# A change to a kernel

A Trainium2 kernel in raw Bass. Each change is traced through the code before it is run; then its result is given, and at the end why.

## The inputs

From the reference program:

~~~python
D_MODEL = 1024
BATCH = 1
SEQ = 512
DEPTH = 2
SSM_GROUP = 16
N_GROUPS = D_MODEL // SSM_GROUP
SSM_STATE = 64
N_HEADS = 16
HEAD_DIM = D_MODEL // N_HEADS
ATTN_DIM = N_HEADS * HEAD_DIM
D_FF = 4 * D_MODEL
Q_BLOCK = 128
N_A_LAYERS = DEPTH // 2
N_B_LAYERS = DEPTH - N_A_LAYERS
RMS_EPS = 1e-6
DT_MIN = 1e-3
DT_MAX = 1e-1
DEPTH_2 = 1
MEM_LEN = 256
DIFF_HEADS = 8
DIFF_HEAD_DIM = 64
DIFF_V_DIM = 2 * DIFF_HEAD_DIM
DIFF_QK_WIDTH = DIFF_HEADS * 2 * DIFF_HEAD_DIM
DIFF_WIDTH = DIFF_HEADS * DIFF_V_DIM
CONV_WIDTH = D_MODEL
CONV_K = 3
MEM_HEADS = 4
MEM_HEAD_DIM = 256
MEM_WIDTH = MEM_HEADS * MEM_HEAD_DIM
N_BRANCH = 3
D_FF_2 = 4 * D_MODEL
NORM_EPS = 1e-6
MASK_VALUE = -1e30
SPLIT_SIZES = (DIFF_QK_WIDTH, DIFF_QK_WIDTH, DIFF_WIDTH, 3 * CONV_WIDTH, MEM_WIDTH, N_BRANCH * D_MODEL)
SPLIT_POINTS = tuple(int(v) for v in np.cumsum(SPLIT_SIZES)[:-1])
PROJ_WIDTH = int(sum(SPLIT_SIZES))
_drawn_inputs = setup_inputs
def setup_inputs(seed=0):
    out = dict(first_inputs(seed))
    for name, value in second_inputs(seed + 1).items():
        if name != "x":
            out[name + "_2"] = value
    return out
def setup_inputs(seed=0):
    import zlib
    import numpy as np
    out = dict(_drawn_inputs(seed))
    spreads = {}
    factors = {'ssm_a_re': 64.0,
     'norm_mem_g_2': 8.0,
     'q_norm_g_2': 6.577,
     'k_norm_g_2': 6.163,
     'lam_k1_2': 2.997,
     'lam_q2_2': 24.141,
     'lam_k2_2': 64.0,
     'subln_g_2': 11.855,
     'mq_norm_g_2': 8.0,
     'mk_norm_g_2': 8.0,
     'norm_mlp_g_2': 3.802}
    for name, (base, spread) in spreads.items():
        noise = np.random.default_rng([zlib.crc32(name.encode()), seed]).standard_normal(out[name].shape)
        drawn = base * np.exp(spread * noise) if base else spread * noise
        out[name] = __import__('jax').numpy.asarray(drawn.astype(out[name].dtype))
    for name, factor in factors.items():
        out[name] = (out[name] * factor).astype(out[name].dtype)
    return out
~~~

## The kernel

This version passes the check below. Parts that the changes do not touch are left out, as marked.

~~~python
import math
from contextlib import ExitStack, contextmanager
import numpy as np
import concourse.bass as bass
from concourse import mybir
F32 = mybir.dt.float32
F32R = mybir.dt.float32r
ACT = mybir.ActivationFunctionType
ALU = mybir.AluOpType
AX = mybir.AxisListType
P = 128
D = 1024
L = 512
KC = D // P
TB = L // P
DFF = 4 * D
QUARTERS = DFF // D
EPS = 1e-6
G = 64
GC = 16
NS = 64
# ... lines 22 to 27 stand in the diff
MH = 4
ML = 256
MB = ML // P
STAGES = [("glu", 16)]
for _m in ("mlp1", "mlp2", "mlp3"):
    if _m == "mlp2":
        STAGES += [("fox_f", 1), ("fox_qkv", 24), ("fox_o", 8)]
    if _m == "mlp3":
# ... lines 36 to 38 left out
               (_m + ".up3", 8), (_m + ".down2", 8), (_m + ".down3", 8)]
FIRST, COUNT, NSLAB = {}, dict(STAGES), 0
for _n, _c in STAGES:
    FIRST[_n] = NSLAB
    NSLAB += _c
RAW = 4
VECS = ["mlp0", "mix1", "kv", "mlp1", "final", "mix_2", "memg", "mlp_2", "cw0", "cw1", "cw2", "bg0", "bg1", "bg2"]
COLS = ["bf", "qg", "kg", "sub", "mq0", "mq1", "mk0", "mk1", "sgn"]
E_OFF = [P * n * (n + 1) // 2 for n in range(TB)]
PERS = [D, 256, 128]
LAM_INIT = 0.8 - 0.6 * math.exp(-0.3 * 0)
STOP = None
class Slab:
    def __init__(self, at, idx, it, body):
        self.at, self.idx, self.it, self.body = at, idx, it, body
    def done(self, d=0):
        n = self.at + d + 1
        return n if self.it is None else self.it * self.body + n
    def raw_full(self, d=0):
        n = 16 * ((self.at + d) // RAW + 1)
        return n if self.it is None else self.it * (16 * self.body // RAW) + n
    def chunk(self, per=1):
        n = self.idx // per
        return n if self.it is None else self.it * (self.body // per) + n
class Counts:
    def __init__(self):
        self.n, self.it, self.per = {}, None, {}
    def up(self, sem, by=1):
        self.n[sem] = self.n.get(sem, 0) + by
        return self.now(sem)
    def now(self, sem, d=0):
        n = self.n.get(sem, 0) + d
        return n if self.it is None or not self.per.get(sem) else self.it * self.per[sem] + n
def loop(eng, cnt, times, per):
    before = {s: cnt.n.get(s, 0) for s in per}
    with eng.Fori(0, times) as it:
        cnt.it, cnt.per = it, per
        yield it
        cnt.it, cnt.per = None, {}
        for s, k in per.items():
            assert cnt.n.get(s, 0) - before[s] == k, (s, cnt.n.get(s, 0) - before[s], k)
            cnt.n[s] = before[s] + k * times
def slabs(eng, cnt, name, per, body=4, peel=0):
    first, count = FIRST[name], COUNT[name]
    if first + count == NSLAB:
        peel = count // body
    for s in range(peel * body):
        yield Slab(first + s, s, None, 0)
    turns = count // body - peel
    if count % body or turns < 2:
        for s in range(peel * body, count):
            yield Slab(first + s, s, None, 0)
        return
    for it in loop(eng, cnt, turns, per):
        for s in range(body):
            yield Slab(first + peel * body + s, peel * body + s, it, body)
def two_blocks(nc, a):
    ctx = ExitStack()
    base = 16512
    KB = 1024
    def at(name, off, shape, dt=F32):
        return nc.alloc_sbuf_tensor_at(name, [P] + list(shape), dt, offset=base + off)
    R = at("resid", 0, [KC, L])
    raw = at("w_raw", 16 * KB, [RAW, D])
    WH = at("w_hi", 32 * KB, [2, D], F32R)
    WL = at("w_lo", 40 * KB, [2, D], F32R)
    M = at("merged", 48 * KB, [KC, L])
# ... lines 106 to 108 left out
    QH, QL = at("q_hi", P3 * KB, [KC, L], F32R), at("q_lo", (P3 + 16) * KB, [KC, L], F32R)
# ... lines 110 to 125 left out
    M_E = at("mem_e", (P2 + 8) * KB, [TB, ML])
    M_PH, M_PL = at("mem_ph", (P2 + 16) * KB, [MB, L], F32R), at("mem_pl", (P2 + 20) * KB, [MB, L], F32R)
    MKH, MKL = at("mk_hi", P4 * KB, [KC, ML], F32R), at("mk_lo", (P4 + 8) * KB, [KC, ML], F32R)
    MVH, MVL = at("mv_hi", (P4 + 16) * KB, [MB, D], F32R), at("mv_lo", (P4 + 24) * KB, [MB, D], F32R)
    so = 48 * KB
    def ss(name, nbytes, shape, dt=F32):
        nonlocal so
        so += nbytes
        assert so <= 192 * KB, so
        return at(name, so - nbytes, shape, dt)
    U = ss("ssm_u", G * NK * 4, [G, NK])
    V = ss("ssm_v", G * NK * 4, [G, NK])
# ... lines 138 to 149 stand in the diff
    TC = ss("tmp_c", GB * (CH + 1) * GC * 4, [GB, CH + 1, GC])
    TW = ss("tmp_w", GB * P * 4, [GB, CH, GC])
    LR, LI = at("lam_re", soT, [CH + 1, G]), at("lam_im", soT + 2304, [CH + 1, G])
    LT = at("lam_t", soT + 4608, [4, G])
    ZB = at("z_b", P1 * KB, [KC, L])
    so = 192 * KB
    lim = 229344 - base
    def sm(name, shape, dt=F32):
# ... lines 158 to 164 left out
    T, T2, SQ, ACC, PSQ = (sm(n, [L]) for n in ("t", "t2", "sq", "acc", "psq"))
    VAL = at("val", (P2 + 28) * KB, [L])
    ident = sm("ident", [P])
# ... lines 168 to 171 left out
    VECT, COLT = sm("vecs", [len(VECS), KC]), sm("cols", [len(COLS)])
    vec = {n: VECT[:, i, :] for i, n in enumerate(VECS)}
    col = {n: COLT[:, i:i + 1] for i, n in enumerate(COLS)}
    lamv = at("lam_v", 62 * KB, [4 * HD])
    mx, sums, rs = sm("mx", [2, TB]), sm("sums", [2, TB]), sm("rs", [2, TB])
    lam2, nlam, epsc = sm("lam2", [2]), sm("nlam", [1]), sm("epsc", [len(PERS)])
    MBUF = (T, VAL, at("val2", (P2 + 24) * KB, [L]), at("val3", (P2 + 30) * KB, [L]))
# ... lines 179 to 185 stand in the diff
        return ctx.enter_context(nc.psum_tensor(name, [P, 512], F32))
    with ctx:
        LIN = [pb("lin0"), pb("lin1")]
        SC = [pb("sc0"), pb("sc1"), pb("sc2"), LIN[1]]
        CS = [SC[0][:, 0:P], SC[2][:, 0:2 * P], SC[0][:, P:L], SC[1][:]]
        BANKS = ((3,), (2, 0), (1,))
        TR = [pb("tr0"), pb("tr1"), pb("tr2")]
        AUX = TR[2]
        def sem(name):
            return ctx.enter_context(nc.semaphore(name))
        s_raw = [sem(f"raw_full{i}") for i in range(RAW)]
        s_hi, s_lo = sem("w_hi_done"), sem("w_lo_done")
        s_used, s_evac = sem("slab_used"), sem("slab_evac")
        s_x, s_hid = sem("x_ready"), sem("hid_ready")
        s_t, s_h = sem("t_ready"), sem("h_ready")
        s_step, s_astep, s_pstep = sem("dve_step"), sem("act_step"), sem("pool_step")
        s_in = [sem(f"in{i}") for i in range(6)]
        s_out = sem("out_written")
        s_ss, s_ms, s_v, s_rt = sem("sumsq_ready"), sem("meansq_ready"), sem("var_ready"), sem("root_ready")
        s_sig, s_sq, s_tp = sem("sig_ready"), sem("square_ready"), sem("transposed")
        s_const = sem("consts_ready")
# ... lines 207 to 216 stand in the diff
        s_ln = sem("ln_ready")
        maskf = SQ[:, 0:P]
        SA_TK = PSQ[:, P:2 * P]
        block = ctx.enter_context(nc.Block())
        def done(*stages):
            return STOP in stages
        @block.sync
        def _(sp):
            def load(slot, slab, full):
                sp.dma_start(raw[:, slot, :], a["w"][bass.ds(slab, 1), :, :].rearrange("a p n -> (a p) n")).then_inc(full, 16)
# ... lines 227 to 230 left out
            with sp.Fori(1, turns) as it:
                for s in range(RAW):
                    sp.wait_ge(s_lo, it * RAW + (s + 1 - RAW))
# ... lines 234 to 237 left out
            if STOP is None:
                for n in range(KC):
                    sp.wait_ge(s_evac, NSLAB - KC + n + 1)
                    sp.dma_start(a["out"][:, n, :], R[:, n, :]).then_inc(s_out, 16)
                sp.wait_ge(s_out, 16 * KC)
            else:
                sp.wait_ge(s_xdone, 1)
                src = {"mrg1": M, "mrg2": M, "mrg3": M}.get(STOP, R)
                sp.dma_start(a["out"], src[:]).then_inc(s_out, 16)
                sp.wait_ge(s_out, 16)
# ... lines 248 to 260 stand in the diff
                    nc.tensor.matmul(out, WH[:, b, w], xh[:, k, 0:cols], start=(k == 0), stop=False)
                    nc.tensor.matmul(out, WH[:, b, w], xl[:, k, 0:cols], start=False, stop=False)
                    last = nc.tensor.matmul(out, WL[:, b, w], xh[:, k, 0:cols], start=False, stop=(k == KC - 1))
                last.then_inc(s_used, 1)
            def mean_square(cols=L, wait=True):
                pe.wait_ge(s_ss, c.up(s_ss))
                nc.tensor.matmul(AUX[:, 0:cols], onesd[:], ACC[:, 0:cols], start=True, stop=True).then_inc(s_ms, 1)
            def stage(name, xh, xl, cols=L, body=4, peel=0):
# ... lines 269 to 288 stand in the diff
                last.then_inc(s_wtt, 1)
                pe.wait_ge(s_wi, c.up(s_wi, 2))
                for g in range(GB):
# ... lines 292 to 305 stand in the diff
                    pe.wait_ge(s_ysum, g // 8 - 1)
                last = nc.tensor.matmul(SC[(g // 8) % 2][:, (g % 8) * NK:(g % 8 + 1) * NK],
                                        CL[:, g, 1:CH + 1, :].rearrange("p j c -> p (j c)"),
# ... lines 309 to 316 stand in the diff
                mean_square()
                hid0 = c.now(s_hid)
                buf = [(AH, AL), (QH, QL)]
                for part in ("up0", "up1", "down0", "up2", "down1", "up3", "down2", "down3"):
                    q = int(part[-1])
                    if part[:-1] == "up":
                        stage(f"{name}.{part}", XH, XL)
# ... lines 324 to 329 left out
            def to_keys(name, xh, xl, cols=L, blocks=TB):
                def turn(t, x_seen):
                    pe.wait_ge(s_x, x_seen)
                    for b in range(blocks):
                        last = nc.tensor.transpose(TR[0][:, b * P:(b + 1) * P], t[:, b * P:(b + 1) * P], ident[:])
                    last.then_inc(s_tp, 1)
                before = None
                for sl in slabs(pe, c, name, {s_x: 4}, peel=1):
                    def mid():
# ... lines 339 to 350 left out
            def causal_scores(qh, ql, kh, kl, rows, extra):
                for qb in (q for bank in BANKS for q in bank):
# ... lines 353 to 361 left out
                    last = nc.tensor.matmul(CS[qb][:, qb * P:n], identr[:], maskr[:], start=False, stop=True)
                    if qb != 2:
                        last.then_inc(s_sc, 1)
            def causal_transposes(E):
                for qb in (q for bank in BANKS for q in bank):
                    off = E_OFF[qb]
                    pe.wait_ge(s_p, c.up(s_p))
                    for kb in range(qb + 1):
                        bank, o, _ = prob_place(kb)
                        o += (qb - kb) * P
                        last = nc.tensor.transpose(TR[bank][:, o:o + P], E[:, off:off + P], ident[:])
                        off += P
                last.then_inc(s_tp, 1)
            def causal_values(out, vh, vl, ph, pl, cols):
                for kb in range(TB):
                    _, _, o = prob_place(kb)
                    n = L - kb * P
                    s = slice(o, o + n)
                    dst = out[:, kb * P:L]
                    nc.tensor.matmul(dst, vh[:, kb, cols], ph[:, s], start=(kb == 0), stop=False)
                    nc.tensor.matmul(dst, vh[:, kb, cols], pl[:, s], start=False, stop=False)
                    last = nc.tensor.matmul(dst, vl[:, kb, cols], ph[:, s], start=False, stop=(kb == TB - 1))
                last.then_inc(s_o, 1)
# ... lines 385 to 389 left out
            def values_turn():
                for b in range(TB):
                    last = nc.tensor.transpose(TR[1][:, b * P:(b + 1) * P], T2[:, b * P:(b + 1) * P], ident[:])
                last.then_inc(s_tp, 1)
# ... lines 394 to 491 left out
            def mem_scores(h):
                for qb in range(TB):
                    out = SC[qb][:, 0:ML]
                    q = slice(qb * P, (qb + 1) * P)
                    for j in range(2):
# ... lines 497 to 499 left out
                        last = nc.tensor.matmul(out, QL[:, ch, q], MKH[:, ch, :], start=False, stop=(j == 1))
                    last.then_inc(s_sc, 1)
            mem_scores(0)
            for h in range(MH):
# ... lines 504 to 508 left out
                for qb in range(TB):
                    pe.wait_ge(s_p, c.up(s_p))
                    for kb in range(MB):
                        last = nc.tensor.transpose(TR[kb][:, qb * P:(qb + 1) * P], M_E[:, qb, kb * P:(kb + 1) * P], ident[:])
                last.then_inc(s_tp, 1)
                pe.wait_ge(s_pl, c.up(s_pl))
                if h >= 1:
                    pe.wait_ge(s_x, c.now(s_x, 2 * h))
                for j in range(2):
                    cols = slice((2 * h + j) * P, (2 * h + j + 1) * P)
                    for kb in range(MB):
                        nc.tensor.matmul((LIN[0], TR[2])[j][:], MVH[:, kb, cols], M_PH[:, kb, :], start=(kb == 0), stop=False)
                        nc.tensor.matmul((LIN[0], TR[2])[j][:], MVH[:, kb, cols], M_PL[:, kb, :], start=False, stop=False)
                        last = nc.tensor.matmul((LIN[0], TR[2])[j][:], MVL[:, kb, cols], M_PH[:, kb, :], start=False, stop=(kb == MB - 1))
                    last.then_inc(s_o, 1)
# ... lines 524 to 530 left out
        def _(act):
            c = Counts()
            def split_hi(sl):
# ... lines 534 to 538 left out
                nc.scalar.activation(WH[:, b, :], raw[:, r, :], ACT.Copy).then_inc(s_hi, 1)
            def f32(ap):
                return ap.bitcast(F32)
            def hi(dst, src, scale=1.0):
                nc.scalar.activation(dst, src, ACT.Copy, scale=scale).then_inc(s_h, 1)
            def root(y, ms, per=D):
                act.wait_ge(s_ms, c.up(s_ms))
                nc.scalar.activation(y, ms, ACT.Ln, bias=epsc[:, PERS.index(per):PERS.index(per) + 1]).then_inc(s_ln, 1)
# ... lines 547 to 558 stand in the diff
            act.wait_ge(s_v, c.up(s_v))
# ... lines 560 to 597 stand in the diff
            def gain(name, n):
                v = vec[name]
                return v[:, bass.ds(n, 1)] if not isinstance(n, int) else v[:, n:n + 1]
            act.wait_ge(s_in[2], 32)
            for sl in slabs(act, c, "glu", {s_t: 2}, peel=1):
                split_hi(sl)
                if sl.idx % 2:
                    n = sl.chunk(2)
                    act.wait_ge(s_used, sl.done())
                    nc.scalar.activation(SQ[:].rearrange("p (k j) -> p j k", j=CH),
                                         LIN[sl.at % 2][:].rearrange("p (j k) -> p j k", j=CH), ACT.Sigmoid).then_inc(s_sig, 1)
# ... lines 609 to 641 left out
            for q in range(4):
                for r, (dst, src) in enumerate(((FQ, FPH), (FQ, FPL), (FK, FNH), (FK, FNL))):
                    act.dma_start(dst[32 * q + r:32 * q + r + 1, :, :].bitcast(F32), src[q:HEADS:4, :].bitcast(F32)).then_inc(s_frow, 16)
# ... lines 645 to 650 left out
            def causal_hi(dst):
                act.wait_ge(s_tp, c.up(s_tp))
                for bank, n in ((0, L), (1, L), (2, 2 * P)):
                    nc.scalar.activation(dst[:, bank * L:bank * L + n], TR[bank][:, 0:n], ACT.Copy).then_inc(s_ph, 1)
            def fox_out(par, ch):
                rows = slice(HD * par, HD * par + HD)
                act.wait_ge(s_o, c.up(s_o))
                nc.scalar.activation(row(QH[rows], ch), TR[0][rows, :], ACT.Copy).then_inc(s_oh, 1)
# ... lines 659 to 729 left out
            for h in range(DH):
# ... lines 731 to 743 left out
                nc.scalar.activation(T[:], TR[0][:], ACT.Copy).then_inc(s_oh, 1)
                nc.scalar.activation(SQ[:], TR[0][:], ACT.Square).then_inc(s_sq, 1)
                root(ACC[:], AUX[:], 2 * HD)
            dif_out(DH - 1)
            def mixed(name, b, last=False):
                for sl in slabs(act, c, name, {s_mg: 2}):
                    split_hi(sl)
                    if sl.idx % 2:
                        act.wait_ge(s_evac, sl.done())
                        nc.scalar.activation(SQ[:], T[:], ACT.Sigmoid, bias=gain(b, sl.chunk(2))).then_inc(s_sig, 1)
                        merged = c.up(s_mg)
                        if last:
                            act.wait_ge(s_mg, merged)
# ... lines 757 to 775 left out
            def mem_head(n, more):
                act.wait_ge(s_tp, c.up(s_tp))
                for kb in range(MB):
                    nc.scalar.activation(M_PH[:, kb, :], TR[kb][:], ACT.Copy).then_inc(s_ph, 1)
                if more:
                    mem_exps()
                for j in range(2):
                    act.wait_ge(s_o, c.up(s_o))
                    nc.scalar.activation(row(QH, n * 2 + j), (LIN[0], TR[2])[j][:], ACT.Copy).then_inc(s_oh, 1)
# ... lines 785 to 793 left out
        def _(dve):
            c = Counts()
            TT, STT, TS = nc.vector.tensor_tensor, nc.vector.scalar_tensor_tensor, nc.vector.tensor_scalar
            def after(ins):
                ins.then_inc(s_step, 1)
                dve.wait_ge(s_step, c.up(s_step))
            def f32(ap):
                return ap.bitcast(F32)
            def split_lo(sl):
# ... lines 803 to 805 left out
                TT(WL[:, b, :], raw[:, r, :], f32(WH[:, b, :]), ALU.subtract).then_inc(s_lo, 1)
            def lo(dst, src, h, ready, scale=1.0):
                dve.wait_ge(s_h, c.up(s_h))
                STT(out=dst, in0=src, scalar=scale, in1=f32(h), op0=ALU.mult, op1=ALU.subtract).then_inc(ready, 1)
# ... lines 810 to 812 left out
            def gain(name, n):
                v = vec[name]
                return v[:, bass.ds(n, 1)] if not isinstance(n, int) else v[:, n:n + 1]
            def split_read():
                dve.wait_ge(s_x, c.now(s_x))
            def inv_root(y, ms, t, eps=EPS):
                dve.wait_ge(s_rt, c.up(s_rt))
                after(STT(out=t, in0=y, scalar=-0.5, in1=y, op0=ALU.mult, op1=ALU.mult))
                after(STT(out=t, in0=ms, scalar=eps, in1=t, op0=ALU.add, op1=ALU.mult))
# ... lines 822 to 828 stand in the diff
            TT(SA["zr"], SA["are"], SA["dt"], ALU.mult).then_inc(s_v, 1)
            dve.wait_ge(s_const, 1)
            after(TT(SA["th"], SA["aim"], SA["dt"], ALU.mult))
            MAGIC = 1.5 * 2.0 ** 23
            after(TS(SA["n"], SA["th"], 1.0 / (2 * math.pi), MAGIC, ALU.mult, ALU.add))
            after(TS(SA["n"], SA["n"], -MAGIC, None, ALU.add))
            for part in TWO_PI:
# ... lines 836 to 841 left out
            TS(SA["th"], SA["th"], PI, -PI, ALU.min, ALU.max).then_inc(s_v, 1)
            inv_root(SA["rms"], AUX[:, 0:NK], SA["root"])
            after(TT(U[:], U[:], SA["rms"].unsqueeze(1).to_broadcast([P, G, NK]), ALU.mult))
            TT(U[:], U[:], SA["gain"].unsqueeze(2).to_broadcast([P, G, NK]), ALU.mult).then_inc(s_u, 1)
# ... lines 846 to 862 left out
            top, bot = slice(0, NS), slice(NS, P)
# ... lines 864 to 867 left out
            nc.vector.tensor_copy(SA["wr"], LR[:, CH, :])
            nc.vector.tensor_copy(SA["wi"][bot], LI[bot, CH, :])
            after(TS(SA["wi"][top], LI[top, CH, :], -1.0, None, ALU.mult))
            dve.wait_ge(s_in[2], 32)
# ... lines 872 to 876 left out
            after(TS(A_["num"], LR[:, 1, :], -1.0, None, ALU.add))
            after(TT(A_["t0"], A_["num"], A_["are"], ALU.mult))
            after(TT(A_["t1"], LI[:, 1, :], A_["aim"], ALU.mult))
            after(TT(A_["fr"], A_["t0"], A_["t1"], ALU.add))
            after(TT(A_["t0"], LI[:, 1, :], A_["are"], ALU.mult))
            after(TT(A_["t1"], A_["num"], A_["aim"], ALU.mult))
            after(TT(A_["fi"], A_["t0"], A_["t1"], ALU.subtract))
# ... lines 884 to 938 stand in the diff
                TT(ys, ys, SC[b % 2][:], ALU.add).then_inc(s_ysum, 1)
            for s in (-2, -1):
                split_lo(Slab(s, 0, None, 0))
            for k in range(KC):
                lo(QL[:, k, :], ZB[:, k, :], QH[:, k, :], s_x)
            dve.wait_ge(s_in[1], 16)
            for sl in slabs(dve, c, "glu", {s_sig: 2, s_t: 2, s_h: 2, s_x: 2}, peel=1):
                if sl.idx % 2 == 0:
                    dve.wait_ge(s_used, sl.done())
                    nc.vector.tensor_copy(VAL[:].rearrange("p (k j) -> p j k", j=CH),
                                          LIN[sl.at % 2][:].rearrange("p (j k) -> p j k", j=CH)).then_inc(s_evac, 1)
                    split_lo(sl)
                else:
# ... lines 952 to 954 left out
                    TT(T[:], VAL[:], SQ[:], ALU.mult).then_inc(s_evac, 1)
                    dve.wait_ge(s_evac, sl.done())
                    TT(row(R, n), row(R, n), T[:], ALU.add).then_inc(s_t, 1)
# ... lines 958 to 960 left out
            if done("glu"):
                dve.sem_inc(s_xdone, 1)
                return
            def mlp(name, next_gain):
                inv_rms(RB[:], AUX[:])
                hid = ((AH, AL), (QH, QL))
                for part in ("up0", "up1", "down0", "up2", "down1", "up3", "down2", "down3"):
                    q = int(part[-1])
                    up = part[:-1] == "up"
                    last = q == QUARTERS - 1
                    for sl in slabs(dve, c, f"{name}.{part}", {s_t: 4, s_h: 4, s_hid: 4} if up else {s_h: 4 * len(next_gain), s_x: 4 * len(next_gain)} if last else {}):
                        dve.wait_ge(s_used, sl.done())
                        n = sl.chunk()
                        if up:
                            TT(T[:], LIN[sl.at % 2][:], RB[:], ALU.mult).then_inc(s_evac, 1)
                            dve.wait_ge(s_evac, sl.done())
                            STT(out=T2[:], in0=T[:], scalar=0.0, in1=T[:], op0=ALU.max, op1=ALU.mult).then_inc(s_t, 1)
# ... lines 978 to 981 left out
                        else:
                            dve.wait_ge(s_evac, sl.done(-1))
                            TT(row(R, n), row(R, n), LIN[sl.at % 2][:], ALU.add).then_inc(s_evac, 1)
# ... lines 985 to 991 left out
            if done("mlp1"):
                dve.sem_inc(s_xdone, 1)
                return
            def keys(name, rb, h, l, cols=L, blocks=TB):
                for sl in slabs(dve, c, name, {s_h: 4, s_x: 4}):
                    dve.wait_ge(s_used, sl.done())
                    TT((T, T2)[sl.idx % 2][:, 0:cols], LIN[sl.at % 2][:, 0:cols], rb, ALU.mult).then_inc(s_evac, 1)
# ... lines 999 to 1009 left out
            STT(out=FS[hd, :], in0=FZ[hd, :], scalar=-1.0, in1=FZ[hd, :], op0=ALU.mult, op1=ALU.max).then_inc(s_v, 1)
            dve.wait_ge(s_rt, c.up(s_rt))
            TS(FT[hd, :], FT[hd, :], 1.0, None, ALU.add).then_inc(s_v, 1)
# ... lines 1013 to 1192 left out
            def mixed(name, first=False, last=False):
# ... lines 1194 to 1198 left out
                for sl in slabs(dve, c, name, per, peel=int(first)):
# ... lines 1200 to 1218 left out
                    if last:
                        dve.wait_ge(s_mg, merged)
                        lo(row(KL, n), row(M, n), row(KH, n), s_x)
            mixed("dif_o", first=True)
            dve.wait_ge(s_mg, c.now(s_mg))
            if done("mrg1"):
                after(nc.vector.memset(T[:, 0:1], 0.0))
                dve.sem_inc(s_xdone, 1)
                return
            mixed("conv_o")
            if done("mrg2"):
                after(nc.vector.memset(T[:, 0:1], 0.0))
                dve.sem_inc(s_xdone, 1)
# ... lines 1232 to 1243 left out
            def mem_head(n, more):
# ... lines 1245 to 1254 left out
                for j in range(2):
                    dve.wait_ge(s_oh, c.up(s_oh))
                    TT(row(QL, n * 2 + j), (LIN[0], TR[2])[j][:], f32(row(QH, n * 2 + j)), ALU.subtract).then_inc(s_x, 1)
# ... lines 1258 to 1263 left out
            if done("mrg3"):
                dve.sem_inc(s_xdone, 1)
# ... lines 1266 to 1269 left out
        def _(pool):
            c = Counts()
            g_ = nc.gpsimd
            def after(ins):
                ins.then_inc(s_pstep, 1)
                pool.wait_ge(s_pstep, c.up(s_pstep))
# ... lines 1276 to 1287 left out
            after(g_.tensor_copy(identr[:], ident[:]))
            for i in range(P // HD):
                after(g_.memset(bo64[i * HD:(i + 1) * HD, i * HD:(i + 1) * HD], 1.0 / HD))
            b16 = bo16.rearrange("p (b c) -> p b c", c=GC)
            after(g_.memset(bo16, 1.0 / D))
            after(g_.affine_select(out=b16, in_=b16, compare_op=ALU.is_ge, fill=0.0, base=0,
                                   pattern=[[-GC, CH], [0, GC]], channel_multiplier=1))
# ... lines 1295 to 1309 stand in the diff
                else:
                    after(g_.tensor_tensor(PSQ[:, 0:cols], src, src, ALU.mult))
                    after(g_.tensor_tensor(ACC[:, 0:cols], ACC[:, 0:cols], PSQ[:, 0:cols], ALU.add))
            for n in range(KC):
                pool.wait_ge(s_t, c.up(s_t))
                square_sum(R[:, n, :], n)
            pool.sem_inc(s_ss, 1)
            if done("glu"): return
            def residual_squares(stage):
                for n in range(KC):
                    pool.wait_ge(s_evac, FIRST[stage] + n + 1)
                    square_sum(R[:, n, :], n)
                pool.sem_inc(s_ss, 1)
# ... lines 1323 to 1326 left out
            pool.sem_inc(s_rows, 1)
# ... lines 1328 to 1335 left out
            pool.sem_inc(s_ss, 1)
# ... lines 1337 to 1340 left out
            pool.sem_inc(s_ss, 1)
# ... lines 1342 to 1345 left out
def kernel(**inputs):
# ... lines 1347 to 1355 left out
        up, down = cols(w1), [cols(w2[q * D:(q + 1) * D]) for q in range(QUARTERS)]
        ups = [up[q * KC:(q + 1) * KC] for q in range(QUARTERS)]
        return [ups[0], ups[1], down[0], ups[2], down[1], ups[3], down[2], down[3]]
    glu = cols(x["ssm_w_glu"][0])
# ... lines 1360 to 1393 left out
    skip = np.zeros((P, G), np.float32)
# ... lines 1395 to 1398 left out
    x_a = xs.reshape(NK, CH, G, GC)[:, ::-1].transpose(1, 3, 2, 0).reshape(P, G, NK)
    lamv = np.concatenate([x[n][0] for n in ("lam_q1_2", "lam_k1_2", "lam_q2_2", "lam_k2_2")])
    arrays = dict(
        w=w, x_a=x_a, x_b=xs.T.reshape(KC, P, L).transpose(1, 0, 2), ssm_s=ssm_s,
        b_re=twice(x["ssm_b_re"][0]), b_im=twice(x["ssm_b_im"][0]),
        c_re=twice(x["ssm_c_re"][0].transpose(0, 2, 1)), c_im=twice(x["ssm_c_im"][0].transpose(0, 2, 1)),
# ... lines 1405 to 1414 left out
~~~

## The check

Each version is built for the chip and then run in the instruction-level simulator with its race detector on. The run must end, and the outputs must be finite and agree with the reference within bounds. A version can fail by a data race, a semaphore race, a deadlock, NaN or inf, wrong values, a read of memory that it has not written, or a refusal by the build. The simulator fills memory that was never written with NaN and refuses most reads of bytes that still belong to an earlier tile.

## Change 1, to the kernel above

~~~diff
--- before.py
+++ after.py
@@ -22,6 +22,9 @@
 CH = P // GC
 NK = L // CH
 GB = 8
+BATCHES = G // GB
+SB = 8
+SI = NK // SB
 HEADS = 16
 HD = 64
 DH = 8
@@ -138,12 +141,14 @@
     Y = ss("ssm_y", G * NK * 4, [G, NK])
     S = ss("ssm_s", G * NK * 4, [G, NK])
     soS = so - G * NK * 4
-    Bre, Bim, Cre, Cim = (at(n, soS + i * G * GC * 4, [G, GC]) for i, n in enumerate(("b_re", "b_im", "c_re", "c_im")))
+    Bre, Bim = (at(n, soS + i * G * GC * 4, [G, GC]) for i, n in enumerate(("b_re", "b_im")))
+    Cre, Cim, B0, DK = (at(n, i * G * GC * 4, [G, GC]) for i, n in enumerate(("c_re", "c_im", "b_0", "d_diag")))
     CL = ss("ssm_cl", G * (CH + 1) * GC * 4, [G, CH + 1, GC])
-    WT = ss("ssm_wt", GB * P * 4, [GB, CH, GC])
-    WI = ss("ssm_wi", GB * P * 4, [GB, P])
-    MT = ss("ssm_mt", GB * P * 4, [GB, P])
-    KP = ss("ssm_kp", GB * (2 * CH - 1) * GC * 4, [GB, 2 * CH - 1, GC])
+    WT = at("ssm_wt", 32 * KB, [GB, CH, GC])
+    WI = at("ssm_wi", 36 * KB, [GB, P])
+    MT = at("ssm_mt", 40 * KB, [2, GB, P])
+    SE, ST1, ST2, ST3 = (at(n, (32 + 2 * i) * KB, [G, SB]) for i, n in enumerate(("scan_e", "scan_1", "scan_2", "scan_3")))
+    KP = ss("ssm_kp", 2 * GB * (2 * CH - 1) * GC * 4, [2, GB, 2 * CH - 1, GC])
     BBr, BBi = ss("bb_re", G * GC * 4, [G, GC]), ss("bb_im", G * GC * 4, [G, GC])
     XT, YT = ss("pow_x", (CH + 1) * G * 4, [CH + 1, G]), ss("pow_y", (CH + 1) * G * 4, [CH + 1, G])
     soT = so
@@ -179,7 +184,7 @@
     MRB = at("mem_rms", (P2 + 26) * KB, [ML])
     SA = {}
     for tile, names in ((T2, "logdt are aim gain skip dt er zr"), (SQ, "th ph sin cos n den fr fi"),
-                        (ACC, "t0 t1 wr wi s1 s2 s3 num"), (T, "ssum var root rms n1")):
+                        (ACC, "t0 t1 wr wi s1 s2 s3 num"), (T, "ssum var root rms w8r w8i")):
         for i, n in enumerate(names.split()):
             SA[n] = tile[:, i * G:(i + 1) * G]
     def pb(name):
@@ -207,10 +212,13 @@
         s_rows, s_frow = sem("f_rows"), sem("f_ready")
         s_sc, s_mx, s_e, s_p = sem("scores_done"), sem("max_ready"), sem("exp_ready"), sem("probs_ready")
         s_ph, s_pl, s_o, s_oh = sem("probs_hi"), sem("probs_lo"), sem("attn_out"), sem("attn_hi")
-        s_cl, s_wt, s_k, s_wtt, s_kp, s_wi = (sem(n) for n in ("cl_ready", "wt_ready", "k_done", "wtt_done", "kp_ready", "wi_ready"))
-        s_mt, s_vy, s_vyr, s_tc, s_tw, s_u = (sem(n) for n in ("mt_full", "vy_done", "vy_read", "tc_ready", "tw_ready", "u_ready"))
-        s_state, s_y2, s_z, s_zd, s_zb = (sem(n) for n in ("states_ready", "y2_done", "z_ready", "z_dram", "zb_full"))
-        s_mg, s_d, s_scan = sem("merged_ready"), sem("d_added"), sem("scan_step")
+        s_tab, s_b0, s_dk, s_cl, s_wt, s_wtt, s_wi = (sem(n) for n in ("tables_ready", "b0_ready", "d_diag_ready", "cl_ready", "wt_ready", "wt_transposed", "wi_ready"))
+        s_k, s_kp, s_vk, s_vr, s_yk, s_yr = (sem(n) for n in ("kernels_done", "kp_ready", "inflow_done", "inflow_read", "within_done", "within_read"))
+        s_mt = [sem(f"mt_full{i}") for i in range(2)]
+        s_u = sem("u_ready")
+        s_state, s_y2, s_z = (sem(n) for n in ("states_ready", "y2_done", "z_ready"))
+        s_zd, s_zb = ([sem(f"{n}{i}") for i in range(2)] for n in ("z_dram", "zb_full"))
+        s_mg, s_scan = sem("merged_ready"), sem("scan_step")
         s_ysum = sem("y_sum")
         s_memin = sem("mem_in")
         s_xdone = sem("x_squares")
@@ -248,13 +256,15 @@
         @block.tensor
         def _(pe):
             c = Counts()
-            def linear(sl, xh, xl, cols=L, mid=None):
+            def linear(sl, xh, xl, cols=L, mid=None, half=None):
                 b = (sl.at) % 2
                 pe.wait_ge(s_lo, sl.done())
                 if sl.at >= 2:
                     pe.wait_ge(s_evac, sl.done(-2))
                 out = LIN[b][:, 0:cols]
                 for k in range(KC):
+                    if k == KC // 2 and half is not None:
+                        half()
                     if k == 3 and mid is not None:
                         mid()
                     w = slice(k * P, (k + 1) * P)
@@ -269,20 +279,13 @@
                 for sl in slabs(pe, c, name, {}, body, peel):
                     linear(sl, xh, xl, cols)
             pe.wait_ge(s_const, 1)
-            pe.wait_ge(s_in[0], 16 * 6)
+            pe.wait_ge(s_in[0], 16 * 4)
             pe.wait_ge(s_u, 1)
             nc.tensor.matmul(AUX[:, 0:NK], bo16, SA["ssum"], start=True, stop=True).then_inc(s_ms, 1)
             pe.wait_ge(s_u, 2)
             pe.sem_inc(s_wtt, 1)
-            c.up(s_wt)
-            for it in loop(pe, c, G // GB, {s_wt: 1, s_wi: 2, s_mt: 16 * CH, s_vyr: 2}):
+            for it in loop(pe, c, BATCHES, {s_wt: 1, s_wi: 2}):
                 pe.wait_ge(s_wt, c.up(s_wt))
-                for g in range(GB):
-                    last = nc.tensor.matmul(SC[g // 4][0:GC, (g % 4) * P:(g % 4 + 1) * P],
-                                            WT[:, g, 0, :],
-                                            CL[:, bass.ds(it * GB + g, 1), 0:CH, :].rearrange("p a j c -> p (a j c)"),
-                                            start=True, stop=True)
-                last.then_inc(s_k, 1)
                 for g in range(GB):
                     last = nc.tensor.transpose(TR[g // 4][:, (g % 4) * P:(g % 4 + 1) * P],
                                                WT[:, g, :, :].rearrange("p j c -> p (j c)"), ident[:])
@@ -292,14 +295,30 @@
                     last = nc.tensor.matmul(SC[2][:, g * NK:(g + 1) * NK], WI[:, g, :],
                                             U[:, bass.ds(it * GB + g, 1), :].rearrange("p a k -> p (a k)"),
                                             start=True, stop=True)
-                last.then_inc(s_vy, 1)
-                pe.wait_ge(s_mt, c.up(s_mt, 16 * CH))
+                last.then_inc(s_vk, 1)
+            def within(b):
+                pe.wait_ge(s_mt[b % 2], 16 * CH * (b // 2 + 1))
+                if b:
+                    pe.wait_ge(s_yr, b)
                 for g in range(GB):
-                    last = nc.tensor.matmul(TR[2][:, g * NK:(g + 1) * NK], MT[:, g, :],
-                                            U[:, bass.ds(it * GB + g, 1), :].rearrange("p a k -> p (a k)"),
+                    last = nc.tensor.matmul(TR[2][:, g * NK:(g + 1) * NK], MT[:, b % 2, g, :], U[:, b * GB + g, :],
                                             start=True, stop=True)
-                last.then_inc(s_vy, 1)
-                pe.wait_ge(s_vyr, c.up(s_vyr, 2))
+                last.then_inc(s_yk, 1)
+            pe.wait_ge(s_b0, 2)
+            pe.wait_ge(s_dk, 1)
+            for b in range(BATCHES):
+                pe.wait_ge(s_cl, b + 1)
+                if b:
+                    pe.wait_ge(s_kp, 2 * b)
+                for g in range(GB):
+                    at_g = b * GB + g
+                    out = SC[g // 4][0:GC, (g % 4) * P:(g % 4 + 1) * P]
+                    nc.tensor.matmul(out, B0[:, at_g, :], CL[:, at_g, 0:CH, :].rearrange("p j c -> p (j c)"), start=True, stop=False)
+                    last = nc.tensor.matmul(out[:, 0:GC], ident[0:GC, 0:GC], DK[0:GC, at_g, :], start=False, stop=True)
+                last.then_inc(s_k, 1)
+                if b:
+                    within(b - 1)
+            within(BATCHES - 1)
             pe.wait_ge(s_state, 1)
             for g in range(G):
                 if g % 8 == 0 and g >= 16:
@@ -309,8 +328,12 @@
                                         S[:, g, :], start=True, stop=True)
                 if g % 8 == 7:
                     last.then_inc(s_y2, 1)
-            pe.wait_ge(s_x, c.up(s_x, KC))
-            stage("glu", QH, QL, peel=1)
+            def second_half():
+                pe.wait_ge(s_x, KC)
+            pe.wait_ge(s_x, KC // 2)
+            c.up(s_x, KC)
+            for sl in slabs(pe, c, "glu", {}, peel=1):
+                linear(sl, QH, QL, half=second_half if sl.at == 0 and sl.it is None else None)
             if done("glu"): return
             def mlp(name):
                 pe.wait_ge(s_x, c.up(s_x, KC))
@@ -547,12 +570,13 @@
                 act.wait_ge(s_ln, c.up(s_ln))
                 nc.scalar.activation(y, y, ACT.Exp, scale=-0.5).then_inc(s_rt, 1)
             act.dma_start(T2[:, 0:5 * G], a["ssm_s"]).then_inc(s_in[0], 16)
-            for dst, name in ((U, "x_a"), (Bre, "b_re"), (Bim, "b_im"), (Cre, "c_re"), (Cim, "c_im")):
+            for dst, name in ((U, "x_a"), (Bre, "b_re"), (Bim, "b_im")):
                 act.dma_start(dst[:], a[name]).then_inc(s_in[0], 16)
+            for dst, name in ((Cre, "c_re"), (Cim, "c_im")):
+                act.dma_start(dst[:], a[name]).then_inc(s_in[4], 16)
             act.dma_start(VECT[:], a["vecs"]).then_inc(s_in[2], 16)
             act.dma_start(COLT[:], a["cols"]).then_inc(s_in[2], 16)
-            act.dma_start(R[:], a["x_b"]).then_inc(s_in[1], 16)
-            act.wait_ge(s_in[0], 16 * 6)
+            act.wait_ge(s_in[0], 16 * 4)
             nc.scalar.activation(SA["dt"], SA["logdt"], ACT.Exp).then_inc(s_astep, 1)
             act.wait_ge(s_v, c.up(s_v))
             nc.scalar.activation(SA["er"], SA["zr"], ACT.Exp).then_inc(s_astep, 1)
@@ -560,38 +584,57 @@
             nc.scalar.activation(SA["sin"], SA["th"], ACT.Sin).then_inc(s_astep, 1)
             nc.scalar.activation(SA["cos"], SA["ph"], ACT.Sin).then_inc(s_astep, 1)
             root(SA["rms"], AUX[:, 0:NK])
+            act.wait_ge(s_tab, 1)
+            for half, src in ((slice(0, NS), BBr), (slice(NS, P), BBi)):
+                nc.scalar.activation(B0[half], src[half], ACT.Copy).then_inc(s_b0, 1)
             c.up(s_wtt)
-            for it in loop(act, c, G // GB, {s_k: 1, s_wtt: 1, s_d: 1, s_mt: 16 * CH, s_vy: 2}):
-                act.wait_ge(s_k, c.up(s_k))
-                for j in range(2):
-                    nc.scalar.activation(KP[0:GC, 4 * j:4 * j + 4, CH - 1:, :].rearrange("p g j c -> p g (j c)"),
-                                         SC[j][0:GC, :].rearrange("p (g n) -> p g n", g=4), ACT.Copy).then_inc(s_kp, 1)
+            for it in loop(act, c, BATCHES, {s_wtt: 1, s_vk: 1}):
                 act.wait_ge(s_wtt, c.up(s_wtt))
                 for j in range(2):
                     nc.scalar.activation(WI[:, 4 * j:4 * j + 4, :].rearrange("p g n -> p (g n)"), TR[j][:], ACT.Copy).then_inc(s_wi, 1)
-                act.wait_ge(s_d, c.up(s_d))
+                act.wait_ge(s_vk, c.up(s_vk))
+                nc.scalar.activation(V[:, bass.ds(it * GB, GB), :].rearrange("p g k -> p (g k)"), SC[2][:], ACT.Copy).then_inc(s_vr, 1)
+            def kernels(par):
+                act.wait_ge(s_k, c.up(s_k))
+                for j in range(2):
+                    nc.scalar.activation(KP[0:GC, par, 4 * j:4 * j + 4, CH - 1:, :].rearrange("p g j c -> p g (j c)"),
+                                         SC[j][0:GC, :].rearrange("p (g n) -> p g n", g=4), ACT.Copy).then_inc(s_kp, 1)
+                act.wait_ge(s_kp, c.up(s_kp, 2))
                 for j in range(CH):
-                    act.dma_start(MT[j * GC:(j + 1) * GC, :, :],
-                                  KP[0:GC, :, j:j + CH, :].rearrange("p g j c -> p g (j c)")).then_inc(s_mt, 16)
-                act.wait_ge(s_vy, c.up(s_vy))
-                nc.scalar.activation(V[:, bass.ds(it * GB, GB), :].rearrange("p g k -> p (g k)"), SC[2][:], ACT.Copy).then_inc(s_vyr, 1)
-                act.wait_ge(s_mt, c.up(s_mt, 16 * CH))
-                act.wait_ge(s_vy, c.up(s_vy))
-                nc.scalar.activation(Y[:, bass.ds(it * GB, GB), :].rearrange("p g k -> p (g k)"), TR[2][:], ACT.Copy).then_inc(s_vyr, 1)
+                    act.dma_start(MT[j * GC:(j + 1) * GC, par, :, :],
+                                  KP[0:GC, par, :, j:j + CH, :].rearrange("p g j c -> p g (j c)")).then_inc(s_mt[par], 16)
+            def within_read(b):
+                act.wait_ge(s_yk, c.up(s_yk))
+                nc.scalar.activation(Y[:, bass.ds(b * GB, GB), :].rearrange("p g k -> p (g k)"), TR[2][:], ACT.Copy).then_inc(s_yr, 1)
+            kernels(0)
+            kernels(1)
+            for it in loop(act, c, BATCHES // 2 - 1, {s_yk: 2, s_k: 2, s_kp: 4}):
+                for par in range(2):
+                    within_read(it * 2 + par)
+                    kernels(par)
+            for b in (BATCHES - 2, BATCHES - 1):
+                within_read(b)
+            act.dma_start(R[:], a["x_b"]).then_inc(s_in[1], 16)
+            act.wait_ge(s_state, 1)
             for s in (-2, -1):
                 split_hi(Slab(s, 0, None, 0))
-            for b in range(G // 8):
-                act.wait_ge(s_ysum, b + 1)
-                ys = Y[:, b * 8:b * 8 + 8, :]
-                nc.scalar.activation(ys, ys, ACT.Gelu_apprx_tanh).then_inc(s_z, 1)
-            act.wait_ge(s_z, G // 8)
-            for j in range(CH):
-                act.dma_start(a["z"][:, j * NK:(j + 1) * NK].rearrange("(g c) k -> c g k", c=GC),
-                              Y[j * GC:(j + 1) * GC, :, :]).then_inc(s_zd, 16)
-            act.wait_ge(s_zd, 16 * CH)
-            act.dma_start(ZB[:], a["z"].rearrange("(n p) t -> p n t", p=P)).then_inc(s_zb, 16)
-            act.wait_ge(s_zb, 16)
+            for h in range(2):
+                for b in range(h * BATCHES // 2, (h + 1) * BATCHES // 2):
+                    act.wait_ge(s_ysum, b + 1)
+                    ys = Y[:, b * GB:(b + 1) * GB, :]
+                    nc.scalar.activation(ys, ys, ACT.Gelu_apprx_tanh).then_inc(s_z, 1)
+                act.wait_ge(s_z, (h + 1) * BATCHES // 2)
+                g = slice(h * G // 2, (h + 1) * G // 2)
+                for j in range(CH):
+                    act.dma_start(a["z"][h * D // 2:(h + 1) * D // 2, j * NK:(j + 1) * NK].rearrange("(g c) k -> c g k", c=GC),
+                                  Y[j * GC:(j + 1) * GC, g, :]).then_inc(s_zd[h], 16)
+            for h in range(2):
+                act.wait_ge(s_zd[h], 16 * CH)
+                act.dma_start(ZB[:, h * KC // 2:(h + 1) * KC // 2, :],
+                              a["z"][h * D // 2:(h + 1) * D // 2].rearrange("(n p) t -> p n t", p=P)).then_inc(s_zb[h], 16)
             for k in range(KC):
+                if k % (KC // 2) == 0:
+                    act.wait_ge(s_zb[k // (KC // 2)], 16)
                 hi(QH[:, k, :], ZB[:, k, :])
             def row(t, n):
                 return t[:, bass.ds(n, 1), :].rearrange("p a t -> p (a t)") if not isinstance(n, int) else t[:, n, :]
@@ -822,7 +865,7 @@
                 after(STT(out=y, in0=t, scalar=1.5, in1=y, op0=ALU.add, op1=ALU.mult))
             def inv_rms(y, ms, cols=L, per=D):
                 inv_root(y, ms, T2[:, 0:cols], EPS * per / D)
-            dve.wait_ge(s_in[0], 16 * 6)
+            dve.wait_ge(s_in[0], 16 * 4)
             after(TT(V[:], U[:], U[:], ALU.mult))
             nc.vector.tensor_reduce(SA["ssum"], V[:].rearrange("p g k -> p k g"), axis=AX.X, op=ALU.add).then_inc(s_u, 1)
             dve.wait_ge(s_astep, 1)
@@ -884,55 +927,59 @@
             after(STT(out=A_["fr"], in0=A_["fr"], scalar=col["sgn"], in1=A_["den"], op0=ALU.mult, op1=ALU.mult))
             after(STT(out=A_["fi"], in0=A_["fi"], scalar=col["sgn"], in1=A_["den"], op0=ALU.mult, op1=ALU.mult))
             fr, fi = (A_[n].unsqueeze(2).to_broadcast([P, G, GC]) for n in ("fr", "fi"))
-            tb = MT[:, 0:GB, :].rearrange("p g n -> p (g n)").rearrange("p (g c) -> p g c", c=GC)
+            tb = MT[:, 0, :, :].rearrange("p g n -> p (g n)").rearrange("p (g c) -> p g c", c=GC)
             after(TT(BBr[:], Bre[:], fr, ALU.mult))
             after(TT(tb, Bim[:], fi, ALU.mult))
             after(TT(BBr[:], BBr[:], tb, ALU.subtract))
             after(TT(BBi[:], Bre[:], fi, ALU.mult))
             after(TT(tb, Bim[:], fr, ALU.mult))
             after(TT(BBi[:], BBi[:], tb, ALU.add))
-            nc.vector.memset(KP[0:GC, :, :, :], 0.0).then_inc(s_step, 1)
-            dve.wait_ge(s_step, c.up(s_step))
-            dve.sem_inc(s_wt, 1)
-            for it in loop(dve, c, G // GB, {s_tc: 1, s_tw: 1, s_wtt: 1, s_kp: 2, s_step: 3}):
-                def tab(t, lo_, n):
-                    return (t[:, lo_:lo_ + n, bass.ds(it * GB, GB)].rearrange("p j g -> p g j").unsqueeze(3)
-                            .to_broadcast([P, GB, n, GC]))
-                def chan(t, n):
-                    return t[:, bass.ds(it * GB, GB), :].unsqueeze(2).to_broadcast([P, GB, n, GC])
-                clb = CL[:, bass.ds(it * GB, GB), :, :]
-                after(TT(clb, chan(Cre, CH + 1), tab(XT, 0, CH + 1), ALU.mult))
-                dve.wait_ge(s_tc, c.up(s_tc))
-                TT(clb, clb, TC[:], ALU.add)
-                dve.wait_ge(s_wtt, c.up(s_wtt))
-                after(TT(WT[:], chan(BBr, CH), tab(XT, 0, CH), ALU.mult))
-                dve.wait_ge(s_tw, c.up(s_tw))
+            dve.sem_inc(s_tab, 1)
+            for it in loop(dve, c, BATCHES, {s_step: 2}):
+                def tab(t):
+                    return (t[:, 0:CH, bass.ds(it * GB, GB)].rearrange("p j g -> p g j").unsqueeze(3)
+                            .to_broadcast([P, GB, CH, GC]))
+                def chan(t):
+                    return t[:, bass.ds(it * GB, GB), :].unsqueeze(2).to_broadcast([P, GB, CH, GC])
+                after(TT(TW[:], chan(BBi), tab(YT), ALU.mult))
+                dve.wait_ge(s_wtt, it + 1)
+                after(TT(WT[:], chan(BBr), tab(XT), ALU.mult))
                 TT(WT[:], WT[:], TW[:], ALU.add).then_inc(s_wt, 1)
-                dve.wait_ge(s_kp, c.up(s_kp, 2))
-                d16 = SA["skip"][0:GC, bass.ds(it * GB, GB)].unsqueeze(2).to_broadcast([GC, GB, GC])
-                i16 = ident[0:GC, 0:GC].unsqueeze(1).to_broadcast([GC, GB, GC])
-                tk = SA_TK[0:GC, :].rearrange("p (g c) -> p g c", c=GC)
-                after(TT(tk, d16, i16, ALU.mult))
-                TT(KP[0:GC, :, CH - 1, :], KP[0:GC, :, CH - 1, :], tk, ALU.add).then_inc(s_d, 1)
-            dve.wait_ge(s_vyr, 2 * G // GB)
+                dve.wait_ge(s_wt, it + 1)
+            W_, W8 = (SA["wr"], SA["wi"]), (SA["w8r"], SA["w8i"])
+            r, i = W_
+            for _ in range(3):
+                TT(SA["t0"], r, r, ALU.mult)
+                TT(SA["t1"], i, i, ALU.mult)
+                after(STT(out=SA["s1"], in0=r, scalar=2.0, in1=i, op0=ALU.mult, op1=ALU.mult))
+                TT(W8[0], SA["t0"], SA["t1"], ALU.subtract)
+                after(nc.vector.tensor_copy(W8[1], SA["s1"]))
+                r, i = W8
+            dve.wait_ge(s_vr, BATCHES)
             nc.vector.memset(S[:, :, 0:1], 0.0)
-            W_r, W_i, t1, t2, t3 = (SA[n] for n in ("wr", "wi", "s1", "s2", "s3"))
-            def at_k(t, k):
-                return t[:, :, bass.ds(k, 1)].rearrange("p g a -> p (g a)")
-            after(nc.vector.tensor_copy(S[:, :, 1], V[:, :, 0]))
-            for it in loop(dve, c, NK - 2, {s_step: 4}):
-                k = it + 1
-                sk = at_k(S, k)
-                TT(t2[top], W_i[bot], sk[bot], ALU.mult).then_inc(s_step, 1)
+            def cmul_add(out, w, s, v, t1, t2, t3):
+                TT(t2[top], w[1][bot], s[bot], ALU.mult).then_inc(s_step, 1)
                 c.up(s_step)
-                TT(t2[bot], W_i[top], sk[top], ALU.mult).then_inc(s_step, 1)
+                TT(t2[bot], w[1][top], s[top], ALU.mult).then_inc(s_step, 1)
                 c.up(s_step)
-                after(TT(t1, W_r, sk, ALU.mult))
-                dve.wait_ge(s_step, c.now(s_step))
-                TT(t3, t1, at_k(V, k), ALU.add).then_inc(s_scan, 1)
-                dve.wait_ge(s_scan, it + 1)
-                after(TT(at_k(S, k + 1), t3, t2, ALU.add))
+                after(TT(t1, w[0], s, ALU.mult))
+                after(TT(t3, t1, v, ALU.add))
+                after(TT(out, t3, t2, ALU.add))
+            def in_block(t, i):
+                t = t[:].rearrange("p g (b i) -> p g b i", i=SI)
+                return t[:, :, :, i] if isinstance(i, int) else t[:, :, :, bass.ds(i, 1)].rearrange("p g b a -> p g (b a)")
+            def wide(w):
+                return [x.unsqueeze(2).to_broadcast([P, G, SB]) for x in w]
+            after(nc.vector.tensor_copy(SE[:], in_block(V, 0)))
+            for it in loop(dve, c, SI - 1, {s_step: 5}):
+                cmul_add(SE[:], wide(W_), SE[:], in_block(V, it + 1), ST1[:], ST2[:], ST3[:])
+            after(nc.vector.tensor_copy(S[:, :, SI], SE[:, :, 0]))
+            for b in range(1, SB - 1):
+                cmul_add(S[:, :, (b + 1) * SI], W8, S[:, :, b * SI], SE[:, :, b], SA["s1"], SA["s2"], SA["s3"])
+            for it in loop(dve, c, SI - 1, {s_step: 5}):
+                cmul_add(in_block(S, it + 1), wide(W_), in_block(S, it), in_block(V, it), ST1[:], ST2[:], ST3[:])
             dve.sem_inc(s_state, 1)
+            dve.wait_ge(s_yr, BATCHES)
             for b in range(G // 8):
                 dve.wait_ge(s_y2, b + 1)
                 ys = Y[:, b * 8:b * 8 + 8, :].rearrange("p g k -> p (g k)")
@@ -1295,15 +1342,22 @@
             after(g_.affine_select(out=b16, in_=b16, compare_op=ALU.is_ge, fill=0.0, base=GC - 1,
                                    pattern=[[GC, CH], [0, GC]], channel_multiplier=-1))
             pool.sem_inc(s_const, 1)
-            for it in loop(pool, c, G // GB, {s_wt: 1}):
-                pool.wait_ge(s_wt, c.up(s_wt))
-                def tab(n):
-                    return (YT[:, 0:n, bass.ds(it * GB, GB)].rearrange("p j g -> p g j").unsqueeze(3)
-                            .to_broadcast([P, GB, n, GC]))
-                def chan(t, n):
-                    return t[:, bass.ds(it * GB, GB), :].unsqueeze(2).to_broadcast([P, GB, n, GC])
-                g_.tensor_tensor(TC[:], chan(Cim, CH + 1), tab(CH + 1), ALU.mult).then_inc(s_tc, 1)
-                g_.tensor_tensor(TW[:], chan(BBi, CH), tab(CH), ALU.mult).then_inc(s_tw, 1)
+            after(g_.memset(KP[0:GC, :, :, :, :], 0.0))
+            pool.wait_ge(s_in[0], 16 * 4)
+            g_.tensor_tensor(DK[0:GC], SA["skip"][0:GC].unsqueeze(2).to_broadcast([GC, G, GC]),
+                             ident[0:GC, 0:GC].unsqueeze(1).to_broadcast([GC, G, GC]), ALU.mult).then_inc(s_dk, 1)
+            pool.wait_ge(s_in[4], 32)
+            pool.wait_ge(s_tab, 1)
+            for b in range(BATCHES):
+                def tab(t):
+                    return (t[:, :, b * GB:(b + 1) * GB].rearrange("p j g -> p g j").unsqueeze(3)
+                            .to_broadcast([P, GB, CH + 1, GC]))
+                def chan(t):
+                    return t[:, b * GB:(b + 1) * GB, :].unsqueeze(2).to_broadcast([P, GB, CH + 1, GC])
+                clb = CL[:, b * GB:(b + 1) * GB, :, :]
+                after(g_.tensor_tensor(clb, chan(Cre), tab(XT), ALU.mult))
+                after(g_.tensor_tensor(TC[:], chan(Cim), tab(YT), ALU.mult))
+                g_.tensor_tensor(clb, clb, TC[:], ALU.add).then_inc(s_cl, 1)
             def square_sum(src, n, cols=L):
                 if isinstance(n, int) and n == 0:
                     after(g_.tensor_tensor(ACC[:, 0:cols], src, src, ALU.mult))
~~~

### Trace

1. Hunks in order.
- Constants: BATCHES=8, SB=8, SI=8 (CH=8, NK=64).
- Layout: Cre, Cim, B0, DK at 0, 4, 8, 12 KB (inside R); WT 32–36 and WI 36–40 KB (over WH); MT, two buffers, 40–48 KB (over WL); SE, ST1–3 at 32/34/36/38 KB; KP doubled. SA loses `n1`, gains `w8r w8i`.
- Semaphores: old handshakes replaced; `s_mt`, `s_zd`, `s_zb` become pairs.
- PE: an inflow loop (TR0, TR1, SC[2]), an unrolled kernel/within pipeline (SC[0], SC[1], TR[2]), `half` in `linear`.
- ACT: c_re/c_im on s_in[4], B0 copies, two loops, later R load, z in halves.
- DVE: WT alone, then a blocked scan. Pool: KP memset, DK, CL.

2. Space. CL 36864 B ends at 148 KB. KP is 2·8·15·16·4 = 15360 B, replacing 4096·3+7680 = 19968 B, so the stack shrinks. The T row of SA holds 6·64 = 384 of 512 columns. Every printed use of `n1` is gone; lines 836–862 are left out and cannot be checked.

3. Can x_b land in R while Cre, Cim, B0 or DK is live? `act.dma_start(R[:], a["x_b"])` now follows `within_read(7)`, which waits s_yk 8. PE increments that after all eight kernel batches, each behind `pe.wait_ge(s_cl, b + 1)`; Pool's add reaching s_cl=8 follows its Cre and Cim reads. B0 and DK reads precede in PE order, and matmuls complete in program order by the Trainium skill's TensorE page. The DMA wait is sufficient.

4. First writers. BBr and BBi end in `after`, then `sem_inc(s_tab, 1)`; ACT waits s_tab and copies both halves of B0. DK: Pool waits s_in[0] at 64, which is now ssm_s, U, Bre, Bim, four DMAs. Cre and Cim: `pool.wait_ge(s_in[4], 32)`, two DMAs. Whether an omitted line also uses s_in[4] is not visible.
KP memset is completed before DK; PE waits s_dk before s_k, so ACT's first KP copy is ordered after zeroing. The memset has four free dimensions, all contiguous, within the four step/num pairs.

5. Is B0 equal to the old WT at j=0? That was BBr·XT[0]+BBi·YT[0]. With power zero equal to 1, and the sign layout in `wi` (negative on top, positive on bottom), this gives BBr on top and BBi on the bottom, exactly the two copies. XT/YT construction is omitted, but this is the layout that makes the printed scan right.

6. Inflow loop. PE first raises s_wtt to 1. Trip 0: DVE waits s_wtt 1, writes TW and WT, s_wt=1; PE transposes, s_wtt=2; ACT (one pre-counted) waits 2, copies WI, s_wi=2; PE writes SC[2], s_vk=1; ACT copies V. Trip 3: DVE waits 4, PE waits s_wt 4 and s_wi 8. Trip 7: DVE waits 8; ACT waits s_wtt 9, s_vk 8.
Could PE overwrite SC[2] while ACT reads the previous inflow? There is no s_vr wait on PE. Trip it+1 waits s_wi=2(it+2), incremented by WI copies issued on ACT after that V copy; ACT is a strict FIFO, so their completion covers it. TR0/TR1 rewrites in trip it+1 come after s_wi of trip it.

7. TC and TW lie over LR, LI, LT. Pool and DVE first write them after the s_tab point, and LR/LI were last read in the fr/fi arithmetic, completed through `after`. TW's reuse waits `s_wt, it + 1`. TC in batch b+1 is written after the completed Cre multiply, itself behind batch b's add on Pool.

8. Kernel matmul. Is the second, narrower matmul safe? `out` is 16×128 with start=True, setting bits on its 128 columns; the DK matmul on columns 0:16 is start=False, so it adds. The next g in that bank clears bits only, after this group is done. ident^T·DK is the diagonal of skip at lag 0, which KP places at index CH-1, as the removed add did. K=16 at partition 0 and M=16 are legal. Columns 16:128 never get stop=True, but that flag has no effect on hardware by the PSUM page, and `causal_scores` ends its groups on a sub-range too.

9. Pipeline by hand. PE b=0: K0, s_k=1. ACT kernels(0): s_kp=2, eight DMAs to s_mt[0]=128. PE b=1: waits s_kp 2, K1, within(0) waits s_mt[0] 128. ACT kernels(1): s_k 2, s_kp 4. ACT trip 0: s_yk 1, s_yr 1, then kernels(0) waits s_k 3. PE b=2: s_kp 4 satisfied, K2, within(1) waits s_mt[1] 128 and s_yr 1. Trip 0 continues: s_yk 2, s_k 4; PE b=3 needs s_kp 6, given. Middle trip 1: reads batches 2 and 3, makes 4 and 5. Last trip 2 makes 6 and 7, then reads 6, 7; within(7) waits s_mt[1] 512 and s_yr 7. No circular wait. Loop counts s_yk 2, s_k 2, s_kp 4 match.
KP[par] and MT[par] are reused only after s_yk for batch b, which implies its DMAs arrived and its matmuls ended. TR[2] was AUX; its readers precede s_u 2.

10. Scan. W8: three squarings, each t0, t1, s1 completed, then both parts completed; w^8. The sign of 2ri keeps the top/bottom pattern. `cmul_add` makes five s_step increments, matching `per`. First loop, it=0: SE=w·SE+V[1]; it=6 uses V[7]. S[8]=SE[0]; b=6 gives S[56]. Final loop it=0 fills index 1, it=6 index 7, always from a completed predecessor. S[0] is zeroed. SE and ST1–3 overwrite WT/WI only after s_vr 8. Inputs of each TT share a start partition (64/64 or 0/0).

11. Tail. WH is written after s_state; WL after s_yr 8, when MT is done. DVE waits s_yr 8 before touching Y, PE waits s_state after within(7). SC[0] was freed through the KP copies.
Halves: h=0 stores groups 0–31, rows 0–511, after s_z 4; ZB chunks 0–3 load after s_zd[0] 128. Second-half stores may still be reading Y (80–96 KB). ZB is at P1, whose definition is omitted; M ends at 64 KB and four 32 KB regions ending at 192 KB put P1 at 64, over V, not Y. V is dead after s_state. QH at P3=128 KB overlays CL, whose last read precedes s_ysum 8.

12. PE glu: first slab waits s_x 4, and `half` at k==4 waits s_x 8. `sl.at == 0 and sl.it is None` holds because peel=1 unrolls the first four. Later slabs follow in order.

13. Weighing. No fault survives on printed lines. The riskiest new access is the inflow rewrite of SC[2] without its own read wait, closed by `pe.wait_ge(s_wi, c.up(s_wi, 2))` over ACT's order; next is ZB against Y, resting on the inferred P1. Remaining risk is another use of s_in[4] or `n1` in omitted lines. A pass is expected; a failure would most likely be a data race.

Verdict before the run: it passes the check (chance of passing: 76 in 100).

### Result

The version passed the check.

## Why change 1 passed

A near version failed with a data race:

~~~text
RaceCondition: Single-core race (core 0)
WRITE(w_hi_51) without proper synchronization with prior op READ(scan_e_111) which is DVE instruction #139, but this WRITE is only synchronized with DVE instructions through #91.
Prior Instruction I-1326 : DVE TensorTensor out=[dt.float32@scan_2_113_set:[[512, 64], [1, 512]]] in=[dt.float32@acc_130_set+32960:[[512, 64], [1, 64], [0, 8]], dt.float32@scan_e_111_set+32768:[[512, 64], [1, 512]]] op=AluOpType.mult  update:S[dve_step]++1
[cut]
~~~

From that version to this one:

~~~diff
--- before.py
+++ after.py
@@ -51,5 +51,5 @@
 PERS = [D, 256, 128]
 LAM_INIT = 0.8 - 0.6 * math.exp(-0.3 * 0)
-STOP = "glu"
+STOP = None
 class Slab:
     def __init__(self, at, idx, it, body):
@@ -217,6 +217,6 @@
         s_mt = [sem(f"mt_full{i}") for i in range(2)]
         s_u = sem("u_ready")
-        s_state, s_y2, s_z, s_zb = (sem(n) for n in ("states_ready", "y2_done", "z_ready", "zb_full"))
-        s_zd = [sem(f"z_dram{i}") for i in range(2)]
+        s_state, s_y2, s_z = (sem(n) for n in ("states_ready", "y2_done", "z_ready"))
+        s_zd, s_zb = ([sem(f"{n}{i}") for i in range(2)] for n in ("z_dram", "zb_full"))
         s_mg, s_scan = sem("merged_ready"), sem("scan_step")
         s_ysum = sem("y_sum")
@@ -616,4 +616,5 @@
                 within_read(b)
             act.dma_start(R[:], a["x_b"]).then_inc(s_in[1], 16)
+            act.wait_ge(s_state, 1)
             for s in (-2, -1):
                 split_hi(Slab(s, 0, None, 0))
@@ -631,8 +632,8 @@
                 act.wait_ge(s_zd[h], 16 * CH)
                 act.dma_start(ZB[:, h * KC // 2:(h + 1) * KC // 2, :],
-                              a["z"][h * D // 2:(h + 1) * D // 2].rearrange("(n p) t -> p n t", p=P)).then_inc(s_zb, 16)
+                              a["z"][h * D // 2:(h + 1) * D // 2].rearrange("(n p) t -> p n t", p=P)).then_inc(s_zb[h], 16)
             for k in range(KC):
                 if k % (KC // 2) == 0:
-                    act.wait_ge(s_zb, 16 * (k // (KC // 2) + 1))
+                    act.wait_ge(s_zb[k // (KC // 2)], 16)
                 hi(QH[:, k, :], ZB[:, k, :])
             def row(t, n):
~~~

Change 1 puts the scan's scratch `SE, ST1, ST2, ST3` at 32 to 40 KB, the same bytes as `WH` (`at("w_hi", 32 * KB, ...)`). ACT's first `split_hi` writes `WH` after `within_read`, whose waits on s_yk order ACT against PE, not against DVE's scan. `act.wait_ge(s_state, 1)` closes this: DVE raises s_state once, by `dve.sem_inc(s_state, 1)` after the last `cmul_add`, whose final `after` has waited for completion.

The near version has no such wait. Its message is a write of `w_hi` against I-1326, a DVE TensorTensor that reads `scan_e` and `acc` and writes `scan_2`. The operands, both starting at partition 64 with an output at partition 0, match `TT(t2[top], w[1][bot], s[bot], ALU.mult)` with `s` as `SE[:]`. The write was synchronized only through DVE #91, the read is #139. The rule is in the message: a write must be ordered behind the prior reads of the bytes. The message does not name the writer; the only printed write to `WH` is in ACT's `split_hi`, and the wait that the passing version adds stands right before the first calls of it.

The near version also shared one `s_zb` between two DMAs, where the first wait was for 16. The Trainium skill's DMA page says a later DMA's increments can fill such a count. The split into `s_zb[h]` removes that; what it alone would have done is not run.

On a chip. No chip run of this version is shown, and a pass in the simulator leaves that open.

The trace in hindsight. The outcome was reached with its weight on another place. Step 11's clause "WH is written after s_state" is what decided it, but it quotes no line and step 13 ranks SC[2] and ZB as riskiest instead. Step 2 is false in "lines 836–862 are left out": the left-out ranges are 836 to 841 and 846 to 862, and the four lines between are printed, without `n1`. Step 6 is false in "DVE waits s_wtt 1, writes TW and WT": the code writes TW first, and the wait on s_wtt stands only before WT. Step 9 is loose in "Last trip 2 makes 6 and 7, then reads 6, 7": trip 2 reads batches 4 and 5, and batches 6 and 7 are read after the loop. The counts of steps 3, 4, 6, 9 and 10 are right: s_in[0] 64, s_wtt 9, s_mt[1] 512, s_kp 6, five s_step per `cmul_add`. The paired `s_zb` was never examined. Step 5 rests on left-out tables, step 11 on inferred P1 and P3. The pass settles, for the simulator, the doubts over s_in[4], `n1` and ZB against Y.

To carry over. When scratch is moved onto bytes that another engine later reuses, as the scan tiles onto `WH`, check that the reusing engine waits on a semaphore raised after the scratch's last access, not only on an earlier handshake. When DMAs in flight together raise one semaphore, check that no wait on it is for less than their full total; otherwise give each its own semaphore.
